# A change to a kernel

A Trainium2 kernel in raw Bass for eight cores. Each change is traced through the code before it is run; then its result is given, and at the end why.

## The inputs

From the reference program:

~~~python
D_MODEL = 1024
BATCH = 16
SEQ = 256
DEPTH = 1
DEC_BATCH = 4
DEC_SEQ = 4096
PAST_LEN = 512
GRID_W = 64
N_ATT_HEADS = 8
DIFF_HEAD_DIM = 64
V_HEAD_DIM = 2 * DIFF_HEAD_DIM
QK_WIDTH = N_ATT_HEADS * 2 * DIFF_HEAD_DIM
D_ATT = N_ATT_HEADS * V_HEAD_DIM
D_LRU = 1024
N_LRU_BLOCKS = 8
LRU_BLOCK = D_LRU // N_LRU_BLOCKS
CONV_WIDTH = 4
LRU_C = 8.0
D_MIX = D_ATT + D_LRU
SPLITS = (QK_WIDTH, 2 * QK_WIDTH, 2 * QK_WIDTH + D_ATT, 2 * QK_WIDTH + 2 * D_ATT, 2 * QK_WIDTH + 2 * D_ATT + D_LRU)
D_IN_TOTAL = 2 * QK_WIDTH + 2 * D_ATT + 2 * D_LRU
ROPE_BASE = 10000.0
Q_BLOCK = 128
EPS = 1e-6
def setup_inputs(seed: int = 0) -> dict:
    key = jax.random.key(seed)
    ks = jax.random.split(key, 32)
    f32 = jnp.float32
    nrm = lambda k, s, sc: jax.random.normal(k, s, f32) * sc
    a0 = jax.random.uniform(ks[20], (DEPTH, 2, D_LRU), f32, 0.9, 0.999)
    s0 = a0 ** (1.0 / LRU_C)
    return {
        "x_prompt": nrm(ks[0], (BATCH, SEQ, D_MODEL), 1.0),
        "x_sample": nrm(ks[1], (DEC_BATCH, DEC_SEQ, D_MODEL), 1.0),
        "cache_k": nrm(ks[2], (DEC_BATCH, DEPTH, PAST_LEN, N_ATT_HEADS, 2 * DIFF_HEAD_DIM), 1.0),
        "cache_v": nrm(ks[3], (DEC_BATCH, DEPTH, PAST_LEN, N_ATT_HEADS, V_HEAD_DIM), 1.0),
        "state_lru": nrm(ks[4], (DEC_BATCH, DEPTH, 2, D_LRU), 0.5),
        "c": nrm(ks[5], (DEC_BATCH, D_MODEL), 1.0),
        "c_ctx": nrm(ks[6], (D_MODEL,), 1.0),
        "w_ada": nrm(ks[7], (DEPTH, D_MODEL, 3 * D_MODEL), 0.5 * D_MODEL ** -0.5),
        "b_ada": nrm(ks[8], (DEPTH, 3 * D_MODEL), 0.02),
        "g_pre": 1.0 + nrm(ks[9], (DEPTH, D_MODEL), 0.02),
        "w_in": nrm(ks[10], (DEPTH, D_MODEL, D_IN_TOTAL), D_MODEL ** -0.5),
        "lambda_q1": nrm(ks[11], (DEPTH, DIFF_HEAD_DIM), 0.1),
        "lambda_k1": nrm(ks[12], (DEPTH, DIFF_HEAD_DIM), 0.1),
        "lambda_q2": nrm(ks[13], (DEPTH, DIFF_HEAD_DIM), 0.1),
        "lambda_k2": nrm(ks[14], (DEPTH, DIFF_HEAD_DIM), 0.1),
        "g_subln": 1.0 + nrm(ks[15], (DEPTH, V_HEAD_DIM), 0.02),
        "conv_w": nrm(ks[16], (DEPTH, CONV_WIDTH, D_LRU), CONV_WIDTH ** -0.5),
        "conv_b": nrm(ks[17], (DEPTH, D_LRU), 0.02),
        "w_rgate": nrm(ks[18], (DEPTH, 2, N_LRU_BLOCKS, LRU_BLOCK, LRU_BLOCK), LRU_BLOCK ** -0.5),
        "b_rgate": nrm(ks[19], (DEPTH, 2, D_LRU), 0.02),
        "w_igate": nrm(ks[21], (DEPTH, 2, N_LRU_BLOCKS, LRU_BLOCK, LRU_BLOCK), LRU_BLOCK ** -0.5),
        "b_igate": nrm(ks[22], (DEPTH, 2, D_LRU), 0.02),
        "lru_lambda": jnp.log(s0) - jnp.log1p(-s0),
        "w_out": nrm(ks[23], (DEPTH, D_MIX, D_MODEL), D_MIX ** -0.5),
        "g_post": 1.0 + nrm(ks[24], (DEPTH, D_MODEL), 0.02),
    }
~~~

## The kernel

This version passes the check below. Parts that the changes do not touch are left out, as marked.

~~~python
import contextlib
import numpy as np
import concourse.bass as bass
import concourse.mybir as mybir
from concourse.bass_utils import run_bass_kernel_spmd
F32 = mybir.dt.float32
BF16 = mybir.dt.bfloat16
AF = mybir.ActivationFunctionType
ALU = mybir.AluOpType
AX = mybir.AxisListType
NCORES = 8
T_S = 4096
T_OWN = 2048
T_P = 512
NTOK = T_OWN + T_P
EPS = 1e-6
LAM_INIT = 0.2
NH = 8
NJ = 8
NU = 146
# ... lines 21 to 32 left out
def job_end(h, p):
    return NU * h + (p if p < 2 else 2 + 18 * (p - 1) - 1)
def pair_end(h, b):
    return job_end(h, 2 * b + 1)
# ... lines 37 to 43 stand in the diff
          ("X", 0, 52), ("C", 1, 55), ("C", 0, 58), ("R", 6, 64), ("I", 6, 65), ("R", 7, 67), ("I", 7, 68), ("R", 8, 70), ("I", 8, 71),
          ("X", 8, 74), ("LG", 0, 79), ("R", 9, 85), ("I", 9, 86), ("R", 10, 88), ("I", 10, 89), ("R", 11, 91), ("I", 11, 92),
          ("C", 8, 94), ("LG", 1, 98), ("R", 12, 106), ("I", 12, 107), ("R", 13, 109), ("I", 13, 110), ("LG", 2, 103),
          ("LG", 3, 114), ("LG", 4, 122)]
def plan_fill():
    want = []
    for h in range(NH):
        base = NU * h
        def put(at, kind, n):
            want.append((base + at, len(want), kind, h, n))
        for g in range(4):
            at = (-104, -70, -33, 13)[g]
# ... lines 56 to 61 left out
        put(-19, "CK", 0)
        for g in range(8):
            put(-18 + 3 * g, "K", g)
# ... lines 65 to 74 stand in the diff
    for at, _, kind, h, n in want:
        if at > slot:
            slot, used = int(np.ceil(at)), 0.0
        cap = 1.2 if slot - at < 5 else 2.4
        if slot >= 0 and used > 0 and used + COST[kind] > cap + 0.9:
            slot, used = slot + 1, 0.0
# ... lines 81 to 84 left out
FILL, FILL_SLOT = plan_fill()
NF = len(FILL)
FIDX = {f: k for k, f in enumerate(FILL)}
ROPES = [f for f in FILL if f[0] in ("K", "Q")]
RIDX = {f: r for r, f in enumerate(ROPES)}
SWAP = {"K": "KS", "Q": "QS", "KS": "K", "QS": "Q"}
# ... lines 91 to 102 stand in the diff
            e = job_end(h, p)
            put("DVE", e, "avs", h, p)
        for p in range(NJOB):
            e = job_end(h, p)
            late = 5 if p < 2 else 1
# ... lines 108 to 117 stand in the diff
        if kind in ("KS", "QS"):
            put("POOL", s + 1, "rope", h, (kind, n))
# ... lines 120 to 138 left out
        if kind == "LG":
            put("DVE", s + 1, "gate_path", h, n)
            piece = 13 if n == 4 else PIECE[G_ORDER[n], 0]
            q = [i for i, b in enumerate(BATCHES) if piece in b][0]
            ready = slot_of("I", h, BATCHES[q][-1]) + 8 + BATCHES[q].index(piece)
# ... lines 144 to 150 stand in the diff
        if kind == "C" and n == 8 and h + 1 < NJ:
            put("DVE", s + 2, "taps", h + 1, 0)
        if kind == "X" and n == 8 and h + 1 < NJ:
            put("POOL", s + 1, "load_wx", h + 1, 0)
# ... lines 155 to 162 left out
    for h in range(NH):
        for b in range(5):
            e = pair_end(h, b) + (5 if b == 0 else 1)
            put("DVE", e + 1, "squares", h, b)
            put("POOL", e + 1, "rstd", h, b)
            put("DVE", e + 4, "apply", h, b)
    for h in range(1, NH):
# ... lines 170 to 178 stand in the diff
    a = list(ap2.ap)
    return bass.AP(ap2.tensor, ap2.offset, [a[0], [0, n]] + a[1:])
def build_program():
    nc = bass.Bass("TRN2", target_bir_lowering=False)
    def din(name, shape, dt=F32):
        return nc.dram_tensor(name, list(shape), dt, kind="ExternalInput").ap()
    def dout(name, shape):
        return nc.dram_tensor(name, list(shape), F32, kind="ExternalOutput").ap()
    xs = din("xs", [T_S, 1024])
    xp = din("xp", [T_P, 1024])
# ... lines 189 to 207 left out
    y_s = dout("y_s", [T_OWN, 1024])
    y_p = dout("y_p", [T_P, 1024])
# ... lines 210 to 212 left out
    mix_d = nc.dram_tensor("mix_d", [2048, NTOK], BF16, kind="Internal").ap()
    gs_d = nc.dram_tensor("gs_d", [128, 2048], F32, kind="Internal").ap()
    place = [(nc.sbuf_base + 31) // 32 * 32]
    def sb(name, free, dt):
        n = int(np.prod(free))
        nb = (n * (4 if dt == F32 else 2) + 31) // 32 * 32
        assert place[0] + nb <= nc.sbuf_usable_end, (name, place[0], nb)
        ap = nc.alloc_sbuf_tensor_at(name, [128, n], dt, offset=place[0]).ap()
        place[0] += nb
        if len(free) == 2:
            ap = ap.rearrange("p (a b) -> p a b", a=free[0])
        elif len(free) == 3:
            ap = ap.rearrange("p (a b c) -> p a b c", a=free[0], b=free[1])
        return ap
# ... lines 227 to 230 left out
    gs = sb("gs", [128], F32)
# ... lines 232 to 236 left out
    nhalf = sb("nhalf", [4], F32)
# ... lines 238 to 254 left out
    gatt = [sb("gatt%d" % i, [4, 128], F32) for i in range(2)]
# ... lines 256 to 261 left out
    o_j = sb("o_j", [4, 128], F32)
# ... lines 263 to 265 left out
    ss_j = sb("ss_j", [4], F32)
    vr_j = sb("vr_j", [4], F32)
# ... lines 268 to 273 stand in the diff
    ub = [sb("ub%d" % i, [512], BF16) for i in range(4)]
    Aset = [sb("A%d" % i, [512], F32) for i in range(NSET)]
    Iset = [sb("I%d" % i, [512], F32) for i in range(NSET)]
    Mset = [sb("M%d" % i, [512], F32) for i in range(NSET)]
    hf = [sb("hf%d" % i, [512], F32) for i in range(2)]
# ... lines 279 to 284 stand in the diff
    csb = sb("csb", [8, 2, 128], F32)
# ... lines 286 to 294 left out
    xt = [sb("xt%d" % i, [1024], F32) for i in range(6)]
# ... lines 296 to 309 stand in the diff
    PV = nc.alloc_psum_tensor("ps_av", [128, 2, 512], F32).ap()
    PF = nc.alloc_psum_tensor("ps_f", [128, 2, 512], F32).ap()
    def bank(i):
        return PS[:, i, :] if i < 4 else (PV[:, i - 4, :] if i < 6 else PF[:, i - 6, :])
    def bank_bf(i):
        return bank(i).bitcast(BF16)
    def fbank(k):
        return PF[:, k % 2, :]
# ... lines 318 to 340 left out
    wout_v = w_out.rearrange("(c p) n -> p c n", p=128)
    mixd_v = mix_d.rearrange("(c p) t -> p c t", p=128)
# ... lines 343 to 346 left out
    with contextlib.ExitStack() as st:
        def sem(name):
            return st.enter_context(nc.semaphore(name))
# ... lines 350 to 371 left out
        s_pe_fill = sem("pe_fill")
        s_evac = [sem("evac%d" % i) for i in range(2)]
# ... lines 374 to 382 left out
        s_a_gt = sem("a_gt")
        s_p_gg = sem("p_gg")
        s_pe_S = sem("pe_S")
        s_a_E = sem("a_E")
# ... lines 387 to 397 left out
        s_d_mix = sem("d_mix")
# ... lines 399 to 412 left out
        s_v_lo = sem("v_lo")
# ... lines 414 to 436 stand in the diff
        def sync_program(e):
            for t_, d_ in ((cs_t.rearrange("p a b -> p (a b)"), cs_d), (bss, bada_ss), (gpre_t, gpre_c), (bg_t, bada_g),
                           (gpo_t, gpost_r), (lam_t.rearrange("p a b -> p (a b)"), lam_v), (gs, gsub_r),
                           (lvec.rearrange("p a b -> p (a b)"), lru_vec)):
                e.dma_start(out=t_, in_=d_).then_inc(s_d_par, 16)
            for ti in range(36):
                if ti >= 6:
                    e.wait_ge(s_v_xn, ti - 5)
                src = xs[ti * 128:(ti + 1) * 128, :] if ti < 32 else xp[(ti - 32) * 128:(ti - 31) * 128, :]
                e.dma_start(out=xt[ti % 6], in_=src).then_inc(s_d_xt[ti % 6], 16)
# ... lines 447 to 454 left out
            e.dma_start(out=gs_d, in_=Gs0.rearrange("p a b -> p (a b)")).then_inc(s_d_gs, 16)
            e.wait_ge(s_d_gs, 16)
            border(e, 1)
            def mix_store(h, b):
                t0 = T_OWN if b == 0 else (b - 1) * 512
                read_out(e, "MT", h, b)
                e.dma_start(out=mix_d[h * 128:(h + 1) * 128, t0:t0 + 512], in_=mixo).then_inc(s_d_mix, 16)
# ... lines 462 to 465 left out
            def lru_store(j, n):
                c = G_ORDER[n]
# ... lines 468 to 511 stand in the diff
        def pool_program(e):
            e.memset(ident, 0.0).then_inc(s_p_ident, 1)
            e.wait_ge(s_p_ident, 1)
            e.affine_select(out=ident, in_=ident, pattern=[[-1, 128]], compare_op=ALU.not_equal, fill=1.0, base=0,
                            channel_multiplier=1).then_inc(s_p_ident, 1)
            e.memset(zero_c, 0.0).then_inc(s_p_ones, 1)
            e.memset(nhalf, -0.5).then_inc(s_p_ones, 1)
            e.memset(vh[:, :, 128:130], 1.0).then_inc(s_p_ones, 1)
            e.memset(vp[:, :, 128:130], 1.0).then_inc(s_p_ones, 1)
            def load_wq(h):
                if h > 0:
                    e.wait_ge(s_pe_fill, max(FIDX[f] for f in FILL if f[1] == h - 1 and f[0] in ("Q", "K", "V", "PK", "PQ", "PT")) + 1)
                e.dma_start(out=wq, in_=wqkv_v[h], max_dma_last_dim=4096).then_inc(s_d_wq, 16)
            def load_wga(h):
                if h > 0:
                    written(e, "G", h - 1, 4)
                e.dma_start(out=wga, in_=wga_v[h], max_dma_last_dim=4096).then_inc(s_d_wga, 16)
            def load_wx(j):
                if j > 0:
                    written(e, "X", j - 1, 8)
                e.dma_start(out=wx, in_=wx_v[j], max_dma_last_dim=4096).then_inc(s_d_wx, 16)
# ... lines 533 to 548 left out
            for pi in range(12):
# ... lines 550 to 552 left out
                if pi == 7:
                    e.dma_start(out=pmat, in_=pmat_d, max_dma_last_dim=4096).then_inc(s_d_pmat, 16)
# ... lines 555 to 563 left out
            def rope_add(kind, h, g):
                r = RIDX[SWAP[kind], h, g]
                read_out(e, kind, h, g)
                if h > 0:
                    if kind == "KS":
                        e.wait_ge(s_pe_S, NU * (h - 1) + 2 + 18 * 7 + 3 + 2 * g + 1)
                    else:
                        e.wait_ge(s_pe_S, NU * (h - 1) + 2 + 18 * (2 * g + 2))
                dst = qT[:, g * 512:(g + 1) * 512] if kind == "QS" else kT[:, 512 + g * 512:512 + (g + 1) * 512]
                e.tensor_tensor(dst, rt1, rt2, ALU.add).then_inc(s_p_rope, 1)
# ... lines 574 to 580 stand in the diff
                if n > 0:
                    e.wait_ge(s_p_rs, n)
                e.tensor_scalar(vr_j, ss_j, 1.0 / 128, EPS, ALU.mult, ALU.add).then_inc(s_p_vr, 1)
# ... lines 584 to 586 left out
                e.tensor_tensor(rs_j, vr_j, nhalf, ALU.pow).then_inc(s_p_rs, 1)
# ... lines 588 to 596 left out
            def gate_square(j, s):
                k = NDC * j + s
                e.wait_ge(s_a_ex, k + 1)
# ... lines 600 to 605 stand in the diff
                    e.wait_ge(s_v_st, 4 * (j + 1))
                    e.tensor_tensor(hf[0], hf[0], hf[1], ALU.add).then_inc(s_p_hs, 1)
                else:
                    e.wait_ge(s_v_sc, NDC * j + PIECE[c, 0] + 1)
                    e.tensor_tensor(hb[c], hf[c % 2], hb[c], ALU.add).then_inc(s_p_hs, 1)
            e.wait_ge(s_p_ones, 4)
            for U in range(U_MIN, U_MAX):
                for step, h, n in STEPS["POOL"].get(U, []):
# ... lines 614 to 635 left out
                    elif step == "load_ck":
# ... lines 637 to 658 stand in the diff
            def mod_shift_scale(pi):
# ... lines 660 to 673 left out
            def h_transposes(g, i):
                ti = 4 * g + i
                pb = (g % 2) * 4
# ... lines 677 to 749 left out
            def rope_swap(k, kind, h, g):
                read_out(e, SWAP[kind], h, g)
                mm(fbank(k), pmat, qb, True, True).then_inc(s_pe_fill, 1)
            def cache_k(k, h):
# ... lines 754 to 756 left out
                x.then_inc(s_pe_fill, 1)
            def mix_transposes(k, h, b):
# ... lines 759 to 761 left out
                x.then_inc(s_pe_fill, 1)
            def lru_conv(k, j, c):
# ... lines 764 to 768 left out
                else:
                    for s in range(2):
                        for tp in range(5):
                            x = mm(fbank(k)[:, s * 256:(s + 1) * 256], wD[:, tp, :], xl[:, 4100 + s * 260 + tp:4100 + s * 260 + tp + 256],
                                   tp == 0 and s == 0, tp == 4, True)
                x.then_inc(s_pe_fill, 1)
            def lru_gate(k, j, s, which):
# ... lines 776 to 781 stand in the diff
                if kind in ("Q", "K", "PQ", "PK"):
                    e.wait_ge(s_d_wq, 16 * (h + 1))
                    project(k, wq[:, :, 0:128] if "Q" in kind else wq[:, :, 128:256], 8 if "P" in kind else n)
                elif kind in ("QS", "KS"):
                    rope_swap(k, kind, h, n)
                elif kind == "V":
                    e.wait_ge(s_d_wq, 16 * (h + 1))
                    project_tiles(k, wq[:, :, 256:384], [slice(i * 128, (i + 1) * 128) for i in range(4 * n, 4 * n + 4)], 128)
                elif kind == "PT":
                    e.wait_ge(s_d_wq, 16 * (h + 1))
                    project_tiles(k, wq[:, :, 128:384], [own_tokens(0, i) for i in (2 * n, 2 * n + 1)], 256)
                elif kind == "G":
                    e.wait_ge(s_d_wga, 16 * (h + 1))
                    project_tiles(k, wga, [own_tokens(n, i) for i in range(4)], 128)
                elif kind == "CK":
                    cache_k(k, h)
                elif kind == "MT":
                    mix_transposes(k, h, n)
                elif kind == "X":
                    e.wait_ge(s_d_wx, 16 * (h + 1))
                    project(k, wx, n)
                elif kind == "LG":
                    e.wait_ge(s_d_wgl, 16 * (h + 1))
                    project(k, wgl, G_ORDER[n])
                elif kind == "C":
                    lru_conv(k, h, n)
                elif kind == "R":
                    e.wait_ge(s_d_wt, 16 * (h + 1))
# ... lines 810 to 826 stand in the diff
                if 0 <= U + 2 < NU * NH:
# ... lines 828 to 842 stand in the diff
            e.wait_ge(s_d_par, 128)
            act(cs_a, cs_t, AF.Tanh, 0.5).then_inc(s_a_cs, 1)
# ... lines 845 to 849 left out
            def square_sum(ti):
# ... lines 851 to 853 left out
                e.activation(out=xn[ti % 4], in_=xt[ti % 6], func=AF.Square, scale=1.0, bias=0.0,
                             accum_out=ssq[:, ti:ti + 1]).then_inc(s_a_ssq, 1)
                e.wait_ge(s_a_ssq, ti + 1)
                act(ssq[:, ti:ti + 1], ssq[:, ti:ti + 1], AF.Sqrt, 1.0 / 1024, EPS).then_inc(s_a_rt, 1)
            def modulate(g):
                j = 0 if g < 8 else 1
                pb = (g % 2) * 4
# ... lines 861 to 871 left out
            def weights(U):
                e.wait_ge(s_pe_S, U + 1)
                if U >= 3:
                    e.wait_ge(s_pe_AV, U - 2)
                b = 2 * (U % 2)
                act(Et[U % 3].rearrange("p a b -> p (a b)"), PS[:, b:b + 2, :].rearrange("p a b -> p (a b)"), AF.Exp, 0.125).then_inc(s_a_E, 1)
# ... lines 878 to 886 stand in the diff
                f = FIDX["R", j, s]
                written(e, "R", j, s)
                if k >= NSET:
                    e.wait_ge(s_v_sc, k - NSET + 1)
                act(Aset[k % NSET], fbank(f), AF.Tanh, 0.5, lcon[:, j, d:d + 1]).then_inc(s_evac[f % 2], 1)
            def lru_i(j, s):
# ... lines 893 to 896 left out
                act(Iset[k % NSET], fbank(f), AF.Tanh, 0.5, lcon[:, j, 2 + d:3 + d]).then_inc(s_evac[f % 2], 1)
                read_out(e, "R", j, s)
                act(Aset[k % NSET], Aset[k % NSET], AF.Exp, lcon[:, j, 4 + d:5 + d], lcon[:, j, 4 + d:5 + d]).then_inc(s_a_ex, 1)
            def roots(j, q):
                for s in BATCHES[q]:
                    k = NDC * j + s
                    e.wait_ge(s_p_M, k + 1)
                    act(Mset[k % NSET], Mset[k % NSET], AF.Sqrt, -1.0, 1.0).then_inc(s_a_sq, 1)
            def lru_gate_tanh(j, n):
# ... lines 906 to 911 stand in the diff
                for step, h, n in STEPS["ACT"].get(U, []):
                    if step == "G":
                        gate_tanh(h, n)
                    elif step == "R":
                        lru_r(h, n)
                    elif step == "I":
                        lru_i(h, n)
                    elif step == "LG":
# ... lines 920 to 932 stand in the diff
            e.wait_ge(s_v_cs, 1)
            e.tensor_scalar(cs_a, cs_a, 0.5, None, ALU.mult).then_inc(s_v_cs, 1)
            e.wait_ge(s_v_cs, 2)
            e.tensor_copy(csb, bcast_last(cs_a.rearrange("p a b -> p (a b)"), 128).rearrange("p (a b) c -> p a b c", a=8)).then_inc(s_v_cs, 1)
            e.tensor_tensor(lam_p, lam_t[:, 0:2, :], lam_t[:, 2:4, :], ALU.mult).then_inc(s_v_lam, 1)
            e.wait_ge(s_v_lam, 1)
            e.tensor_reduce(small[:, 0:2], lam_p, AX.X, ALU.add).then_inc(s_v_lam, 1)
# ... lines 940 to 942 left out
            e.tensor_scalar(nlam[:, 0:1], small[:, 4:5], LAM_INIT, -1.0, ALU.add, ALU.mult).then_inc(s_v_lam, 1)
# ... lines 944 to 948 left out
            def normalise(ti):
                e.wait_ge(s_a_rt, ti + 1)
                e.reciprocal(rstd[:, ti:ti + 1], ssq[:, ti:ti + 1]).then_inc(s_v_rc, 1)
                e.wait_ge(s_v_rc, ti + 1)
                e.tensor_scalar(xn[ti % 4], xt[ti % 6], rstd[:, ti:ti + 1], None, ALU.mult).then_inc(s_v_xn, 1)
            def modulate(g):
                j = 0 if g < 8 else 1
                pb = (g % 2) * 4
# ... lines 957 to 1001 left out
            def take_prompt(kind, h):
                k = FIDX[kind, h, 0]
                written(e, kind, h, 0)
                if h > 0:
                    e.wait_ge(s_pe_S, NU * (h - 1) + 2)
                e.tensor_copy(kTp if kind == "PK" else qTp, fbank(k)).then_inc(s_evac[k % 2], 1)
            def take_prompt_kv(h, n):
# ... lines 1009 to 1014 left out
                if h > 0:
                    e.wait_ge(s_pe_AV, NU * (h - 1) + 2)
                e.tensor_copy(nk_st, kv[:, :, 0:128])
                e.tensor_copy(nv_st, kv[:, :, 128:256])
                e.tensor_copy(vp[:, 2 * n:2 * n + 2, 0:128], kv[:, :, 128:256]).then_inc(s_evac[k % 2], 1)
            def take_cache_k(h):
                k = FIDX["CK", h, 0]
                written(e, "CK", h, 0)
                if h > 0:
                    e.wait_ge(s_pe_S, NU * (h - 1) + 2 + 18 * 7 + 2)
                e.tensor_copy(kT[:, 0:512], fbank(k).bitcast(BF16)[:, 0:512]).then_inc(s_evac[k % 2], 1)
            def gate(h, b):
# ... lines 1027 to 1033 stand in the diff
                e.wait_ge(s_pe_AV, job_end(h, p) + 1)
                if n >= 2:
                    e.wait_ge(s_v_o, 2 * (n - 1))
                e.tensor_copy(avs[n % 2].rearrange("p (a b) c -> p a (b c)", a=2), PV[:, :, 0:258]).then_inc(s_v_avs, 1)
            def finish_job(h, p):
# ... lines 1039 to 1046 left out
                e.reciprocal(rden, a_[:, :, 128]).then_inc(s_v_rd, 1)
                e.wait_ge(s_v_rd, n + 1)
                e.tensor_scalar(rden[:, 2:4], rden[:, 2:4], nlam[:, 0:1], None, ALU.mult).then_inc(s_v_rd2, 1)
                for qs in range(2):
                    e.tensor_scalar(a_[:, qs, 0:128], a_[:, qs, 0:128], rden[:, qs:qs + 1], None, ALU.mult).then_inc(s_v_o1, 1)
                e.wait_ge(s_v_rd2, n + 1)
                for qs in range(2):
                    e.wait_ge(s_v_o1, 2 * n + qs + 1)
                    e.scalar_tensor_tensor(o_j[:, 2 * (p % 2) + qs, :], a_[:, 2 + qs, 0:128], rden[:, 2 + qs:3 + qs], a_[:, qs, 0:128],
                                           ALU.mult, ALU.add).then_inc(s_v_o, 1)
            def sub_squares(h, b):
# ... lines 1058 to 1061 left out
                e.tensor_tensor(osq, o_j, o_j, ALU.mult).then_inc(s_v_osq, 1)
# ... lines 1063 to 1065 left out
                e.tensor_reduce(ss_j, osq, AX.X, ALU.add).then_inc(s_v_ss, 1)
            def sub_apply(h, b):
                n = 5 * h + b
                e.wait_ge(s_p_rs, n + 1)
                e.wait_ge(s_p_gg, n + 1)
# ... lines 1071 to 1085 stand in the diff
                for tp in range(5):
                    x = e.tensor_scalar(wD[:, tp, :], ident, lvec[:, j, tp:tp + 1], None, ALU.mult)
                x.then_inc(s_v_wD, 1)
            def take_x(j, c):
# ... lines 1090 to 1095 left out
                if c < 8:
                    e.tensor_copy(xl[:, 2 + c * 512:2 + (c + 1) * 512], fbank(k)).then_inc(s_evac[k % 2], 1)
                else:
                    e.tensor_copy(xl[:, 4100:4620].rearrange("p (a b) -> p a b", a=2)[:, :, 2:258],
                                  fbank(k).rearrange("p (a b) -> p a b", a=2)).then_inc(s_evac[k % 2], 1)
# ... lines 1101 to 1115 left out
            def scan(j, s):
# ... lines 1117 to 1127 left out
                if c == 8:
                    e.wait_ge(s_p_hs, 5 * j + 3 + d)
                    for q in range(2):
                        sl = slice(q * 256, (q + 1) * 256)
# ... lines 1132 to 1136 left out
                elif d == 0:
# ... lines 1138 to 1140 left out
                    e.tensor_tensor_scan(hf[c % 2], A_, I_, init, ALU.mult, ALU.add).then_inc(s_v_sc, 1)
                else:
                    init = lcon[:, j, 7:8] if c == 7 else hb[(c + 1) % 4][:, 0:1]
                    e.tensor_tensor_scan(hb[c % 4][:, ::-1], A_[:, ::-1], I_[:, ::-1], init, ALU.mult, ALU.add).then_inc(s_v_sc, 1)
            def prompt_states(j):
                e.wait_ge(s_v_sc, NDC * j + 14)
                for q in range(2):
                    e.tensor_scalar(st_out[:, j, 2 * q:2 * q + 1], hf[0][:, q * 256 + 255:q * 256 + 256], 0.5, None, ALU.mult).then_inc(s_v_st, 1)
                    e.tensor_scalar(st_out[:, j, 2 * q + 1:2 * q + 2], hf[1][:, q * 256:q * 256 + 1], 0.5, None, ALU.mult).then_inc(s_v_st, 1)
            def gate_path(j, n):
                k = FIDX["LG", j, n]
                e.wait_ge(s_a_gg, 5 * j + n + 1)
                e.scalar_tensor_tensor(sg, sg, 1.0, fbank(k), ALU.add, ALU.mult).then_inc(s_evac[k % 2], 1)
            def lru_out(j, n):
                q = 5 * j + n
                c = G_ORDER[n]
                e.wait_ge(s_p_hs, q + 1)
                read_out(e, "LG", j, n)
# ... lines 1159 to 1174 stand in the diff
                    if step == "avs":
                        take_job(h, n)
# ... lines 1177 to 1192 left out
                    elif step == "CK":
                        take_cache_k(h)
# ... lines 1195 to 1202 stand in the diff
                        take_x(h, n)
                    elif step == "C":
# ... lines 1205 to 1210 left out
                        prompt_states(h)
                    elif step == "gate_path":
# ... lines 1213 to 1223 stand in the diff
        block.scalar(scalar_program)
        block.vector(vector_program)
# ... lines 1226 to 1243 left out
def kernel(x_prompt, x_sample, cache_k, cache_v, state_lru, c, c_ctx, w_ada, b_ada, g_pre, w_in,
# ... lines 1245 to 1282 left out
    for core in range(NCORES):
# ... lines 1284 to 1286 left out
        xs = x_sample[b][::-1] if rev else x_sample[b]
# ... lines 1288 to 1340 left out
~~~

## The check

Each version is built for the chip and then run in the instruction-level simulator with its race detector on. The run must end, and the outputs must be finite and agree with the reference within bounds. A version can fail by a data race, a semaphore race, a deadlock, NaN or inf, wrong values, a read of memory that it has not written, or a refusal by the build. The simulator fills memory that was never written with NaN and refuses most reads of bytes that still belong to an earlier tile.

## Change 1, to the kernel above

~~~diff
--- before.py
+++ after.py
@@ -37,7 +37,11 @@
 def uslot(c):
     return 0 if c == 8 else c % 4
 COST = {"K": 1.75, "Q": 1.75, "X": 1.75, "LG": 1.75, "PK": 1.75, "PQ": 1.75, "V": 1.85, "G": 1.85, "PT": 1.8, "C": 1.1,
-        "KS": 0.3, "QS": 0.3, "R": 0.3, "I": 0.3, "MT": 0.3, "CK": 0.3}
+        "KS": 0.3, "QS": 0.3, "R": 0.3, "I": 0.3, "MT": 0.3, "CK": 0.3, "O": 3.8}
+LRU_FIRST = -36
+LRU_STRIDE = 125
+OUT_TILES = [16, 17, 18, 19] + list(range(16))
+LAST = NU * (NH - 1)
 LRU_AT = [("X", 7, 0), ("X", 6, 3), ("C", 7, 6), ("X", 5, 8), ("C", 6, 11), ("R", 0, 12), ("I", 0, 13), ("X", 4, 15), ("C", 5, 17),
           ("R", 1, 18), ("I", 1, 19), ("R", 2, 21), ("I", 2, 22), ("X", 3, 24), ("C", 4, 27), ("X", 2, 30), ("C", 3, 33),
           ("R", 3, 38), ("I", 3, 39), ("R", 4, 41), ("I", 4, 42), ("X", 1, 44), ("C", 2, 47), ("R", 5, 49), ("I", 5, 50),
@@ -65,10 +69,14 @@
             put(-18 + 3 * g + 2, "KS", g)
             put(-15 + 3 * g, "V", g)
         for b in range(5):
-            put((-8, 16, 50, 84, 118)[b], "G", b)
+            put((-8, 16, 50, 84, 118)[b] if h < NH - 1 else -40 + 3 * b, "G", b)
             put(pair_end(0, b) + (8 if b else 12), "MT", b)
         for kind, n, at in LRU_AT:
-            put(2 + 1.1 * at, kind, n)
+            want.append((LRU_FIRST + LRU_STRIDE * h + 1.02 * at, len(want), kind, h, n))
+    for i in range(20):
+        for hc in range(2):
+            at = 38 + 3.375 * (2 * i + hc) if i < 16 else NU + 8 + i
+            want.append((LAST + at, len(want), "O", i, hc))
     want.sort()
     order, slots = [], []
     slot, used = int(want[0][0]), 0.0
@@ -91,12 +99,13 @@
 HT_USERS = ("K", "Q", "V", "PK", "PQ", "PT", "G", "X", "LG")
 HT_DONE = max(k for k, f in enumerate(FILL) if f[0] in HT_USERS) + 1
 U_MIN = min(FILL_SLOT[0], -2)
-U_MAX = NU * NH + 14
+U_MAX = NU * NH + 46
 def slot_of(kind, h, n):
     return FILL_SLOT[FIDX[kind, h, n]]
 def plan_steps():
     at = {e: {} for e in ("ACT", "DVE", "POOL", "SP")}
     def put(e, slot, step, h, n):
+        assert slot < U_MAX
         at[e].setdefault(slot, []).append((step, h, n))
     for h in range(NH):
         for p in range(NJOB):
@@ -108,10 +117,21 @@
             put("DVE", e + late, "finish", h, p)
     for k, (kind, h, n) in enumerate(FILL):
         s = FILL_SLOT[k]
-        if kind in ("G", "R", "I", "LG"):
+        if kind in ("G", "R", "I", "LG", "O"):
             put("ACT", s, kind, h, n)
         else:
             put("DVE", s, kind, h, n)
+        if kind == "O":
+            put("DVE", s, kind, h, n)
+            if n == 0:
+                put("SP", s - 8, "rows", h, 0)
+            else:
+                put("POOL", s + 1, "out_rstd", h, 0)
+                put("DVE", s + 2, "out_scale", h, 0)
+                put("POOL", s + 2, "out_add", h, 0)
+                put("SP", s + 3, "out_store", h, 0)
+                if h % 4 == 3 and h < 12:
+                    put("SP", s + 1, "load_mix", 0, h // 4 + 2)
         if kind == "G":
             put("DVE", s + 1, "gate", h, n)
             put("POOL", s + 2, "gate_scale", h, n)
@@ -144,7 +164,7 @@
             out = max(s + 2, ready)
             put("DVE", out, "lru_out", h, n)
             put("SP", out + 1, "lru_store", h, n)
-        if kind == "MT":
+        if kind == "MT" and h < NH - 1:
             put("SP", s + 1, "mix_store", h, n)
         if kind == "PT":
             put("SP", s + 1, "kv_store", h, n)
@@ -170,9 +190,12 @@
         done = max(slot_of(*f) for f in FILL if f[1] == h - 1 and f[0] in ("Q", "K", "V", "PK", "PQ", "PT"))
         put("POOL", done + 1, "load_wq", h, 0)
         put("POOL", NU * (h - 1) + 131, "load_cv", h, 0)
+    put("POOL", WO_SLOT, "load_wO", 0, 0)
+    put("SP", FILL_SLOT[HT_DONE - 1] + 1, "load_last", 0, 0)
     return at
+WO_SLOT = LRU_FIRST + LRU_STRIDE * NH + 4
 STEPS = plan_steps()
-OUT_TILES = [16, 17, 18, 19] + list(range(16))
+assert min(slot_of("G", NH - 1, b) for b in range(5)) > WO_SLOT
 def bcast_last(ap2, n):
     return bass.AP(ap2.tensor, ap2.offset, list(ap2.ap) + [[0, n]])
 def bcast_mid(ap2, n):
@@ -268,6 +291,7 @@
     rs_j = sb("rs_j", [4], F32)
     att_b = sb("att_b", [4, 128], BF16)
     mixo = sb("mixo", [512], BF16)
+    lru_place = place[0]
     xl = sb("xl", [T_S + 4 + 2 * 260], BF16)
     wD = sb("wD", [5, 128], BF16)
     uf = [sb("uf%d" % i, [512], F32) for i in range(4)]
@@ -279,6 +303,7 @@
     hb = [sb("hb%d" % i, [512], F32) for i in range(4)]
     sg = sb("sg", [512], F32)
     lru_b = sb("lru_b", [512], BF16)
+    after_lru = place[0]
     place[0] = shared
     cs_t = sb("cs_t", [8, 2], F32)
     cs_a = sb("cs_a", [8, 2], F32)
@@ -296,14 +321,19 @@
     xn = [sb("xn%d" % i, [1024], BF16) for i in range(4)]
     ssq = sb("ssq", [40], F32)
     rstd = sb("rstd", [40], F32)
+    place[0] = lru_place
+    wO = sb("wO", [16, 1024], BF16)
+    gat7 = [sb("gat7_%d" % i, [4, 128], F32) for i in range(5)]
+    mix7 = [sb("mix7_%d" % i, [512], BF16) for i in range(2)]
+    junk = sb("junk", [512], BF16)
+    ss_e = sb("ss_e", [20, 2], F32)
+    vr_e = sb("vr_e", [20], F32)
+    rs_e = sb("rs_e", [20], F32)
+    assert place[0] <= after_lru
     place[0] = ht_place
-    wO = sb("wO", [16, 1024], BF16)
-    mt = [sb("mt%d" % i, [16, 128], BF16) for i in range(2)]
-    xr = [sb("xr%d" % i, [1024], F32) for i in range(2)]
-    yt = [sb("yt%d" % i, [1024], F32) for i in range(2)]
-    junk2 = sb("junk2", [1024], BF16)
-    ss_e = sb("ss_e", [20], F32)
-    rs_e = sb("rs_e", [20], F32)
+    mt = [sb("mt%d" % i, [15, 512], BF16) for i in range(2)]
+    xr = [sb("xr%d" % i, [1024], F32) for i in range(4)]
+    yt = [sb("yt%d" % i, [1024], F32) for i in range(4)]
     Gs = sb("Gs", [2, 1024], F32)
     assert place[0] <= after_hT
     PS = nc.alloc_psum_tensor("ps_s", [128, 4, 512], F32).ap()
@@ -414,23 +444,24 @@
         s_d_lo = sem("d_lo")
         s_v_st = sem("v_st")
         s_d_nst = sem("d_nst")
-        s_d_wO = [sem("d_wO%d" % i) for i in range(4)]
+        s_d_wO = sem("d_wO")
         s_d_Gs = sem("d_Gs")
         s_d_mt = [sem("d_mt%d" % i) for i in range(2)]
-        s_d_xr = [sem("d_xr%d" % i) for i in range(2)]
-        s_pe_o = sem("pe_o")
+        s_d_xr = [sem("d_xr%d" % i) for i in range(4)]
         s_a_so = sem("a_so")
-        s_a_ro = sem("a_ro")
-        s_v_ro = sem("v_ro")
+        s_p_ve = sem("p_ve")
+        s_p_ro = sem("p_ro")
         s_v_yt = sem("v_yt")
         s_p_yt = sem("p_yt")
-        s_d_y = [sem("d_y%d" % i) for i in range(2)]
+        s_d_y = [sem("d_y%d" % i) for i in range(4)]
         block = st.enter_context(nc.Block())
         def border(e, k):
             e.drain().then_inc(s_bar, 1)
             e.wait_ge(s_bar, 5 * k)
         def written(e, kind, h, n):
             e.wait_ge(s_pe_fill, FIDX[kind, h, n] + 1)
+        def gate_of(h, b):
+            return gat7[b] if h == NH - 1 else gatt[(5 * h + b) % 2]
         def read_out(e, kind, h, n):
             k = FIDX[kind, h, n]
             e.wait_ge(s_evac[k % 2], k // 2 + 1)
@@ -468,44 +499,53 @@
                 t0 = T_OWN if c == 8 else c * 512
                 e.wait_ge(s_v_lo, 5 * j + n + 1)
                 e.dma_start(out=mix_d[(8 + j) * 128:(9 + j) * 128, t0:t0 + 512], in_=lru_b).then_inc(s_d_lo, 16)
+            def rows_of(dst, i):
+                t = OUT_TILES[i]
+                return dst[0][t * 128:(t + 1) * 128, :] if t < 16 else dst[1][(t - 16) * 128:(t - 15) * 128, :]
             def load_rows(i):
-                t = OUT_TILES[i]
-                sl = i % 2
-                src = xs[t * 128:(t + 1) * 128, :] if t < 16 else xp[(t - 16) * 128:(t - 15) * 128, :]
-                if i >= 2:
-                    e.wait_ge(s_p_yt, i - 1)
-                e.dma_start(out=xr[sl], in_=src).then_inc(s_d_xr[sl], 16)
-            def load_mix(i):
-                t = OUT_TILES[i]
-                sl = i % 2
-                if i >= 2:
-                    e.wait_ge(s_pe_o, i - 1)
-                e.wait_ge(s_d_mix, 16 * (5 * (NH - 1) + 1 + (0 if t >= 16 else 1 + t // 4)))
-                e.dma_start(out=mt[sl], in_=mixd_v[:, :, t * 128:(t + 1) * 128]).then_inc(s_d_mt[sl], 16)
+                if i == 0:
+                    e.wait_ge(s_pe_fill, HT_DONE)
+                if i >= 4:
+                    e.wait_ge(s_p_yt, i - 3)
+                e.dma_start(out=xr[i % 4], in_=rows_of((xs, xp), i)).then_inc(s_d_xr[i % 4], 16)
+            def load_mix(b):
+                t0 = T_OWN if b == 0 else (b - 1) * 512
+                if b >= 2:
+                    written(e, "O", 4 * (b - 2) + 3, 1)
+                e.dma_start(out=mt[b % 2][:, 0:7, :], in_=mixd_v[:, 0:7, t0:t0 + 512]).then_inc(s_d_mt[b % 2], 16)
+                e.dma_start(out=mt[b % 2][:, 7:15, :], in_=mixd_v[:, 8:16, t0:t0 + 512]).then_inc(s_d_mt[b % 2], 16)
+            def load_last():
+                e.wait_ge(s_pe_fill, HT_DONE)
+                e.wait_ge(s_d_lo, 16 * 5 * NJ)
+                e.wait_ge(s_d_mix, 16 * 5 * (NH - 1))
+                load_mix(0)
+                load_mix(1)
+                e.dma_start(out=Gs.rearrange("p a b -> p (a b)"), in_=gs_d).then_inc(s_d_Gs, 16)
+            def out_store(i):
+                e.wait_ge(s_p_yt, i + 1)
+                e.dma_start(out=rows_of((y_s, y_p), i), in_=yt[i % 4]).then_inc(s_d_y[i % 4], 16)
             for U in range(U_MIN, U_MAX):
                 for step, h, n in STEPS["SP"].get(U, []):
                     if step == "table":
                         load_table(n)
                     elif step == "mix_store":
-                        if (h, n) == (NH - 1, 4):
-                            continue
                         mix_store(h, n)
                     elif step == "kv_store":
                         kv_store(h, n)
                     elif step == "lru_store":
                         lru_store(h, n)
+                    elif step == "load_last":
+                        load_last()
+                    elif step == "load_mix":
+                        load_mix(n)
+                    elif step == "rows":
+                        load_rows(h)
+                    elif step == "out_store":
+                        out_store(h)
             e.wait_ge(s_v_st, 4 * NJ)
             e.dma_start(out=nst, in_=st_out.rearrange("p a b -> p (a b)")).then_inc(s_d_nst, 16)
-            e.wait_ge(s_pe_fill, HT_DONE)
-            e.dma_start(out=Gs.rearrange("p a b -> p (a b)"), in_=gs_d).then_inc(s_d_Gs, 16)
-            e.wait_ge(s_d_lo, 16 * 5 * NJ)
-            for i in range(2):
-                load_rows(i)
-                load_mix(i)
-            mix_store(NH - 1, 4)
-            for i in range(2, 20):
-                load_rows(i)
-                load_mix(i)
+            for i in range(4):
+                e.wait_ge(s_d_y[i], 16 * 5)
             e.wait_ge(s_d_nst, 16)
             e.wait_ge(s_d_nk, 16 * 2 * NH)
             e.wait_ge(s_d_nv, 16 * 2 * NH)
@@ -574,7 +614,8 @@
             def gate_scale(h, b):
                 n = 5 * h + b
                 read_out(e, "G", h, b)
-                e.tensor_tensor(gatt[n % 2], gatt[n % 2], bcast_mid(gs, 4), ALU.mult).then_inc(s_p_gg, 1)
+                ga = gate_of(h, b)
+                e.tensor_tensor(ga, ga, bcast_mid(gs, 4), ALU.mult).then_inc(s_p_gg, 1)
             def sub_rstd(h, b):
                 n = 5 * h + b
                 e.wait_ge(s_v_ss, n + 1)
@@ -600,6 +641,23 @@
                 if k >= NSET:
                     e.wait_ge(s_v_im, k - NSET + 1)
                 e.tensor_tensor(Mset[k % NSET], Aset[k % NSET], Aset[k % NSET], ALU.mult).then_inc(s_p_M, 1)
+            def load_wO():
+                e.wait_ge(s_v_lo, 5 * NJ)
+                e.wait_ge(s_d_lo, 16 * 5 * NJ)
+                for c4 in range(4):
+                    e.dma_start(out=wO[:, c4 * 4:(c4 + 1) * 4, :], in_=wout_v[:, c4 * 4:(c4 + 1) * 4, :],
+                                max_dma_last_dim=4096).then_inc(s_d_wO, 16)
+            def out_rstd(i):
+                e.wait_ge(s_a_so, 2 * i + 2)
+                e.tensor_tensor(vr_e[:, i:i + 1], ss_e[:, i, 0:1], ss_e[:, i, 1:2], ALU.add).then_inc(s_p_ve, 1)
+                e.wait_ge(s_p_ve, 2 * i + 1)
+                e.tensor_scalar(vr_e[:, i:i + 1], vr_e[:, i:i + 1], 1.0 / 1024, EPS, ALU.mult, ALU.add).then_inc(s_p_ve, 1)
+                e.wait_ge(s_p_ve, 2 * i + 2)
+                e.tensor_tensor(rs_e[:, i:i + 1], vr_e[:, i:i + 1], nhalf[:, 0:1], ALU.pow).then_inc(s_p_ro, 1)
+            def out_add(i):
+                e.wait_ge(s_v_yt, i + 1)
+                e.wait_ge(s_d_xr[i % 4], 16 * (i // 4 + 1))
+                e.tensor_tensor(yt[i % 4], yt[i % 4], xr[i % 4], ALU.add).then_inc(s_p_yt, 1)
             def add_states(j, n):
                 c = G_ORDER[n]
                 if c == 8:
@@ -637,22 +695,12 @@
                         load_ck(h)
                     elif step == "load_cv":
                         load_cv(h)
-                if U == FILL_SLOT[HT_DONE - 1] + 1:
-                    e.wait_ge(s_pe_fill, HT_DONE)
-                    for c4 in range(4):
-                        e.dma_start(out=wO[:, c4 * 4:(c4 + 1) * 4, :], in_=wout_v[:, c4 * 4:(c4 + 1) * 4, :],
-                                    max_dma_last_dim=4096).then_inc(s_d_wO[c4], 16)
-            for i in range(20):
-                sl = i % 2
-                t = OUT_TILES[i]
-                e.wait_ge(s_v_yt, i + 1)
-                e.wait_ge(s_d_xr[sl], 16 * (i // 2 + 1))
-                e.tensor_tensor(yt[sl], yt[sl], xr[sl], ALU.add).then_inc(s_p_yt, 1)
-                e.wait_ge(s_p_yt, i + 1)
-                dst = y_s[t * 128:(t + 1) * 128, :] if t < 16 else y_p[(t - 16) * 128:(t - 15) * 128, :]
-                e.dma_start(out=dst, in_=yt[sl]).then_inc(s_d_y[sl], 16)
-            e.wait_ge(s_d_y[0], 160)
-            e.wait_ge(s_d_y[1], 160)
+                    elif step == "load_wO":
+                        load_wO()
+                    elif step == "out_rstd":
+                        out_rstd(h)
+                    elif step == "out_add":
+                        out_add(h)
         def tensor_program(e):
             def mm(out, lhsT, rhs, start, stop, skip=False):
                 return e.matmul(out, lhsT=lhsT, rhs=rhs, start=start, stop=stop, skip_group_check=skip)
@@ -776,6 +824,15 @@
                 c, d = DC[s]
                 e.wait_ge(s_p_ub, 9 * j + C_ORDER.index(c) + 1)
                 mm(fbank(k), wt[:, 2 * d + which, :], ub[uslot(c)], True, True).then_inc(s_pe_fill, 1)
+            def project_out(k, i, hc):
+                b, tile = divmod(i, 4)
+                cols = slice(tile * 128, (tile + 1) * 128)
+                e.wait_ge(s_d_mt[b % 2], 32 * (b // 2 + 1))
+                e.wait_ge(s_d_wO, 64)
+                for c in range(15):
+                    mm(fbank(k), mt[b % 2][:, c, cols], wO[:, c if c < 7 else c + 1, hc * 512:(hc + 1) * 512], c == 0, False)
+                read_out(e, "MT", NH - 1, b)
+                mm(fbank(k), mix7[b % 2][:, cols], wO[:, 7, hc * 512:(hc + 1) * 512], False, True).then_inc(s_pe_fill, 1)
             def fill(k):
                 kind, h, n = FILL[k]
                 bank_free(k)
@@ -810,17 +867,8 @@
                     lru_gate(k, h, n, 0)
                 elif kind == "I":
                     lru_gate(k, h, n, 1)
-            def project_out(i):
-                sl = i % 2
-                e.wait_ge(s_d_mt[sl], 16 * (i // 2 + 1))
-                if i >= 2:
-                    e.wait_ge(s_v_yt, i - 1)
-                for hc in range(2):
-                    for c in range(16):
-                        if i == 0 and hc == 0 and c % 4 == 0:
-                            e.wait_ge(s_d_wO[c // 4], 16)
-                        x = mm(bank(2 * sl + hc), mt[sl][:, c, :], wO[:, c, hc * 512:(hc + 1) * 512], c == 0, c == 15)
-                x.then_inc(s_pe_o, 1)
+                elif kind == "O":
+                    project_out(k, h, n)
             e.wait_ge(s_d_pmat, 16)
             k = 0
             for U in range(U_MIN, U_MAX):
@@ -828,15 +876,9 @@
                     scores(U + 2)
                 if 0 <= U < NU * NH:
                     values(U)
-                while k < NF - 1 and FILL_SLOT[k] == U:
+                while k < NF and FILL_SLOT[k] == U:
                     fill(k)
                     k += 1
-            e.wait_ge(s_a_E, NU * NH)
-            project_out(0)
-            project_out(1)
-            fill(NF - 1)
-            for i in range(2, 20):
-                project_out(i)
         def scalar_program(e):
             def act(out, in_, func, scale=1.0, bias=0.0):
                 return e.activation(out=out, in_=in_, func=func, scale=scale, bias=bias)
@@ -878,9 +920,11 @@
             def gate_tanh(h, b):
                 n = 5 * h + b
                 written(e, "G", h, b)
-                if n >= 2:
+                if h == NH - 1:
+                    e.wait_ge(s_d_lo, 16 * 5 * NJ)
+                elif n >= 2:
                     e.wait_ge(s_v_att, n - 1)
-                act(gatt[n % 2].rearrange("p a b -> p (a b)"), fbank(FIDX["G", h, b]), AF.Tanh, 0.5).then_inc(s_a_gt, 1)
+                act(gate_of(h, b).rearrange("p a b -> p (a b)"), fbank(FIDX["G", h, b]), AF.Tanh, 0.5).then_inc(s_a_gt, 1)
             def lru_r(j, s):
                 c, d = DC[s]
                 k = NDC * j + s
@@ -906,6 +950,10 @@
                 written(e, "LG", j, n)
                 e.wait_ge(s_v_lo, 5 * j + n)
                 act(sg, fbank(FIDX["LG", j, n]), AF.Tanh, 0.5).then_inc(s_a_gg, 1)
+            def out_squares(i, hc):
+                written(e, "O", i, hc)
+                e.activation(out=junk, in_=fbank(FIDX["O", i, hc]), func=AF.Square, scale=1.0, bias=0.0,
+                             accum_out=ss_e[:, i, hc:hc + 1]).then_inc(s_a_so, 1)
             for U in range(U_MIN, U_MAX):
                 if 0 <= U + 2 < NU * NH:
                     weights(U + 2)
@@ -920,13 +968,8 @@
                         lru_gate_tanh(h, n)
                     elif step == "roots":
                         roots(h, n)
-            for i in range(20):
-                pb = (i % 2) * 2
-                e.wait_ge(s_pe_o, i + 1)
-                pso = PS[:, pb:pb + 2, :].rearrange("p a b -> p (a b)")
-                e.activation(out=junk2, in_=pso, func=AF.Square, scale=1.0, bias=0.0, accum_out=ss_e[:, i:i + 1]).then_inc(s_a_so, 1)
-                e.wait_ge(s_a_so, i + 1)
-                act(ss_e[:, i:i + 1], ss_e[:, i:i + 1], AF.Sqrt, 1.0 / 1024, EPS).then_inc(s_a_ro, 1)
+                    elif step == "O":
+                        out_squares(h, n)
         def vector_program(e):
             e.wait_ge(s_a_cs, 1)
             e.scalar_tensor_tensor(cs_a, cs_a, 1.0, cs_t, ALU.add, ALU.mult).then_inc(s_v_cs, 1)
@@ -1027,7 +1070,7 @@
                 k = FIDX["G", h, b]
                 n = 5 * h + b
                 e.wait_ge(s_a_gt, n + 1)
-                ga = gatt[n % 2].rearrange("p a b -> p (a b)")
+                ga = gate_of(h, b).rearrange("p a b -> p (a b)")
                 e.scalar_tensor_tensor(ga, ga, 1.0, fbank(k), ALU.add, ALU.mult).then_inc(s_evac[k % 2], 1)
             def take_job(h, p):
                 n = NJOB * h + p
@@ -1071,15 +1114,17 @@
                 if n > 0:
                     written(e, "MT", (n - 1) // 5, (n - 1) % 5)
                 for i in range(4):
-                    x = e.scalar_tensor_tensor(att_b[:, i, :], o_j[:, i, :], rs_j[:, i:i + 1], gatt[n % 2][:, i, :], ALU.mult, ALU.mult)
+                    x = e.scalar_tensor_tensor(att_b[:, i, :], o_j[:, i, :], rs_j[:, i:i + 1], gate_of(h, b)[:, i, :], ALU.mult, ALU.mult)
                 x.then_inc(s_v_att, 1)
             def take_mix(h, b):
                 n = 5 * h + b
                 k = FIDX["MT", h, b]
                 written(e, "MT", h, b)
-                if n > 0:
+                if h == NH - 1 and b >= 2:
+                    written(e, "O", 4 * (b - 2) + 3, 1)
+                elif h < NH - 1 and n > 0:
                     e.wait_ge(s_d_mix, 16 * n)
-                e.tensor_copy(mixo, fbank(k).bitcast(BF16)[:, 0:512]).then_inc(s_evac[k % 2], 1)
+                e.tensor_copy(mix7[b % 2] if h == NH - 1 else mixo, fbank(k).bitcast(BF16)[:, 0:512]).then_inc(s_evac[k % 2], 1)
             def taps(j):
                 if j > 0:
                     written(e, "C", j - 1, 8)
@@ -1159,16 +1204,20 @@
                 if q > 0:
                     e.wait_ge(s_d_lo, 16 * q)
                 e.scalar_tensor_tensor(lru_b, hf[0] if c == 8 else hb[c], 0.25, sg, ALU.mult, ALU.mult).then_inc(s_v_lo, 1)
-            def project_out(i):
-                sl = i % 2
+            def take_out(i, hc):
+                k = FIDX["O", i, hc]
+                e.wait_ge(s_a_so, 2 * i + hc + 1)
+                if i >= 4:
+                    e.wait_ge(s_d_y[i % 4], 16 * (i // 4))
+                e.tensor_copy(yt[i % 4][:, hc * 512:(hc + 1) * 512], fbank(k)).then_inc(s_evac[k % 2], 1)
+            def out_scale(i):
                 j = 0 if OUT_TILES[i] < 16 else 1
-                e.wait_ge(s_a_ro, i + 1)
-                e.reciprocal(rs_e[:, i:i + 1], ss_e[:, i:i + 1]).then_inc(s_v_ro, 1)
-                e.wait_ge(s_v_ro, i + 1)
-                if i >= 2:
-                    e.wait_ge(s_d_y[sl], 16 * (i // 2))
-                pso = PS[:, 2 * sl:2 * sl + 2, :].rearrange("p a b -> p (a b)")
-                e.scalar_tensor_tensor(yt[sl], pso, rs_e[:, i:i + 1], Gs[:, j, :], ALU.mult, ALU.mult).then_inc(s_v_yt, 1)
+                e.wait_ge(s_p_ro, i + 1)
+                read_out(e, "O", i, 0)
+                read_out(e, "O", i, 1)
+                if i == 0:
+                    e.wait_ge(s_d_Gs, 16)
+                e.scalar_tensor_tensor(yt[i % 4], yt[i % 4], rs_e[:, i:i + 1], Gs[:, j, :], ALU.mult, ALU.mult).then_inc(s_v_yt, 1)
             taps(0)
             for U in range(U_MIN, U_MAX):
                 for step, h, n in STEPS["DVE"].get(U, []):
@@ -1195,8 +1244,11 @@
                     elif step == "gate":
                         gate(h, n)
                     elif step == "MT":
-                        if (h, n) != (NH - 1, 4):
-                            take_mix(h, n)
+                        take_mix(h, n)
+                    elif step == "O":
+                        take_out(h, n)
+                    elif step == "out_scale":
+                        out_scale(h)
                     elif step == "taps":
                         taps(h)
                     elif step == "X":
@@ -1213,11 +1265,6 @@
                         gate_path(h, n)
                     elif step == "lru_out":
                         lru_out(h, n)
-            e.wait_ge(s_d_Gs, 16)
-            project_out(0)
-            take_mix(NH - 1, 4)
-            for i in range(1, 20):
-                project_out(i)
         block.sync(sync_program)
         block.gpsimd(pool_program)
         block.tensor(tensor_program)
~~~

### Trace

1. The diff in order, with what each part touches.
 - Plan constants: cost of "O", `LRU_FIRST`, `LRU_STRIDE`, `LAST`. LRU fills now sit at -36 + 125h + 1.02·at.
 - `plan_fill`: "G" of the last head moves to `-40 + 3 * b`; forty "O" fills are added.
 - `plan_steps`: new ACT, DVE, POOL and SP steps for "O"; the `mix_store` of head 7 is dropped; `load_wO` and `load_last` are added; `U_MAX` grows by 32 slots.
 - SBUF: `wO`, `gat7`, `mix7`, `junk`, `ss_e`, `vr_e`, `rs_e` go over the LRU buffers; `mt`, `xr`, `yt`, `Gs` go over hT.
 - Semaphores: one `s_d_wO`; four each of `s_d_xr` and `s_d_y`; `s_p_ve` and `s_p_ro` are new.
 - SP: `load_rows`, `load_mix`, `load_last`, `out_store`. POOL: `gate_scale`, `load_wO`, `out_rstd`, `out_add`. PE: `project_out` as a fill. ACT: `gate_tanh`, `out_squares`. DVE: `sub_apply`, `take_mix`, `take_out`, `out_scale`. The tail loops go.

2. Space over the LRU. `wO` is 16·1024·2 = 32768 bytes, `gat7` 5·2048 = 10240, `mix7` 2048, `junk` 1024, and `ss_e`, `vr_e`, `rs_e` 160 + 96 + 96. The sum is 46432. The LRU side, without the sets, is 9248 + 1280 + 8192 + 4096 + 4096 + 8192 + 2048 + 1024 = 38176, plus 6144 per set. Two sets already exceed the need, so `assert place[0] <= after_lru` holds for any `NSET` of at least 2.

3. Space over hT. `mt` is 2·15360 = 30720, `xr` 16384, `yt` 16384, `Gs` 8192: 71680. The allocation of hT is left out. The 36 token tiles of 128 by 1024 in BF16 would need 8·4608·2 = 73728, which leaves 2048. The exact bound stands on an unseen line.

4. Slot limits at build. The last "O" is wanted at 1022 + 146 + 8 + 19 = 1195. At cost 3.8 each takes a slot alone, so the eight wanted from 1192 on end near 1199 or 1200, and `out_store` three later. `U_MAX` is 1168 + 46 = 1214, so `assert slot < U_MAX` holds. `WO_SLOT` is -36 + 1000 + 4 = 968, and the last head's first "G" is wanted at 1022 - 40 = 982, so that assertion holds too.

5. Does anything still use the LRU bytes when `wO` arrives? `load_wO` waits for `s_v_lo` at 40 and `s_d_lo` at 640: all forty `lru_out` steps and their stores. `prompt_states` is ahead of those through `s_v_st` and `s_p_hs`. `gate_tanh` of head 7 waits for `s_d_lo` at 640 before writing `gat7`. Bytes are handed over in order.

6. Order of the LRU fills at the new stride. LG 4 of block j is wanted at -36 + 125j + 124.4, and the first X of j + 1 at -36 + 125j + 125, so blocks stay in order. `load_wx` of j + 1 follows X 8 of j, at about 75 in the block. No inversion arises here.

7. Order of the "G" fills, by hand, since each head uses the single buffer `wga`.
 - Head 5, base 730: its fifth "G" is at 848. Head 6, base 876: 868, 892, 926, 960, 994. Head 6's first follows head 5's last.
 - Head 7, base 1022, by `-40 + 3 * b`: 982, 985, 988, 991, 994.
 - `want.sort()` orders by the wanted slot. So G(7,0) at 982, G(7,1), G(7,2) and G(7,3) at 991 all precede G(6,4) at 994. At the tie, G(7,4) has the later insertion count and follows G(6,4).
 - The placement loop raises `slot` while walking the sorted list; what is printed of it moves fills later but never past one another.

8. Can the weights of head 7 be in `wga` when G(7,0) issues? PE executes `e.wait_ge(s_d_wga, 16 * (h + 1))`, which is 128 for h = 7. Each `load_wga` adds 16, so 128 needs the eighth load, `load_wga(7)`. That function begins:
   `if h > 0: written(e, "G", h - 1, 4)`
 which waits for `s_pe_fill` at `FIDX["G", 6, 4] + 1`. The POOL step that calls it is in left-out lines, but this wait is inside the function, so its slot does not matter.

9. Can PE reach G(6,4) without passing G(7,0)? `while k < NF and FILL_SLOT[k] == U: fill(k); k += 1` issues fills in index order on one engine, and each fill adds one to `s_pe_fill`. By step 7, FIDX of G(7,0) is below FIDX of G(6,4). With PE stopped at the wait inside G(7,0), the count is at most FIDX[G,7,0], less than FIDX[G,6,4] + 1. POOL waits for that count and PE waits for POOL's DMA. No other printed increment feeds `s_d_wga`. The cycle closes on every schedule. The hang guide in the Trainium skill names this form: an unsatisfiable set of semaphore waits.

10. Did the former plan have this? G(7,0) was at 1022 - 8 = 1014, twenty after 994. The inversion is created by the moved slots alone. The counts share it: `gate` waits `s_a_gt` for `n + 1` with n = 5h + b, so for G(7,0) it wants 36 while only 34 tanh results precede it. That gives a second obstacle of the same kind.

11. Could POOL stop earlier, at `load_wO` in slot 968? It needs all forty `lru_out` steps, and those need `add_states` on POOL. The last I of block 7 is wanted at 839 + 112.2 = 951, and `ready` is about eight to ten slots later. LG 4 is wanted near 963, so `lru_out` falls near 966. The slot of `add_states` is in left-out lines, so this stays open; a failure there would also be a hang.

12. Remaining places, briefly.
 - `out_rstd` runs on POOL with SBUF operands only, its `s_p_ve` counts 2i + 1 and 2i + 2 agree with its two increments, and its input waits for `s_a_so` at 2i + 2.
 - `take_out` waits for `out_squares` through `s_a_so`, so ACT and DVE do not read one bank together.
 - `load_mix(b)` for b ≥ 2 waits for O(4(b-2)+3, 1), the last reader of that `mt` half. `project_out` wants 32·(b//2 + 1), two DMAs of 16 per load, which agrees.
 - `load_rows(4)` waits for `s_p_yt` at 1, the add that last read `xr[0]`.
 - `Gs` waits for `s_d_Gs`.

13. Weighing. Accesses over the reused buffers close on visible waits, and the build assertions that can be formed hold. The inversion of steps 7 to 9 is certain: PE should stop at G(7,0) near slot 982, before any "O" runs, with POOL waiting on a fill queued behind it. A hang is forecast.

Verdict before the run: it deadlocks (chance of passing: 3 in 100).

### Result

The version deadlocked.

~~~text
DeadlockException: Deadlock detected!
simulate(): machine quiescent with 5 timeline(s) still parked — deadlock:
  Core 0: DVE waits for ACT, ACT waits for PE, PE waits for PL, PL waits for DVE.
  Core 0: DVE is stuck at I-37997 (EventSemaphore, just before kernel.py:1074): a_gt (Sem141) is 34 and must be >= 36. ACT I-32713 (Activation, kernel.py:884) would add 1, but comes 2 instructions after I-32711, where ACT is stuck; 5 more instructions would add to it.
  Core 0: ACT is stuck at I-32711 (EventSemaphore, just before kernel.py:884): pe_fill (Sem128) is 742 and must be >= 743. PE I-24272 (Matmult, kernel.py:706) would add 1, but comes 32 instructions after I-24240, where PE is stuck; 81 more instructions would add to it.
  Core 0: PE is stuck at I-24240 (EventSemaphore, just before kernel.py:706): d_wga (Sem132) is 112 and must be >= 128. PL I-2035 (DMACopy, kernel.py:568) would add 16, but comes 18 instructions after I-2017, where PL is stuck.
  Core 0: PL is stuck at I-2017 (EventSemaphore, just before kernel.py:618): evac0 (Sem129) is 371 and must be >= 372. DVE I-37998 (TensorScalarPtr, kernel.py:1074) would add 1, but comes 1 instruction after I-37997, where DVE is stuck; 40 more instructions would add to it.
  Core 0: SP is stuck at I-614 (EventSemaphore, just before kernel.py:482): evac0 (Sem129) is 371 and must be >= 374. DVE I-37998 (TensorScalarPtr, kernel.py:1074) would add 1, but comes 1 instruction after I-37997, where DVE is stuck; 40 more instructions would add to it.
~~~

## Trying a fix

Steps 7 to 10 found it. PE holds fill 742, G(7,0), at d_wga 112 of 128; PL reads evac0 371 of 372 for that fill, short of load_wga(7). DVE's a_gt 34 of 36 is step 10's miscount. Head 7's gates must follow G(6,4).

~~~diff
--- before.py
+++ after.py
@@ -70,5 +70,5 @@
             put(-15 + 3 * g, "V", g)
         for b in range(5):
-            put((-8, 16, 50, 84, 118)[b] if h < NH - 1 else -40 + 3 * b, "G", b)
+            put((-8, 16, 50, 84, 118)[b] if h < NH - 1 else -8 + 5 * b, "G", b)
             put(pair_end(0, b) + (8 if b else 12), "MT", b)
         for kind, n, at in LRU_AT:
~~~

Head 7's gates are now wanted at 1014, 1019, 1024, 1029 and 1034, after G(6,4) at 994, so the weight reload and the tanh count follow fill order. The last gate still precedes Q(7,3) at 1035 and the first O at 1060; gat7 holds all five. The risks are crowding among the K and V fills, which could push a fill past its scores, and a fault in the output steps, which no run has reached yet. Chance of passing: 80 in 100.

The patched version failed with a data race.

~~~text
RaceCondition: Single-core race (core 0)
WRITE(junk_149) without proper synchronization with prior op WRITE(junk_149) which is Activation instruction #1823, but this WRITE is only synchronized with Activation instructions through #1822.
Prior Instruction I-33343 : ACT Activation out=[dt.bfloat16@junk_149_set:[[512, 128], [1, 512]], dt.float32@ss_e_150_set+32:[[40, 128], [1, 1]]] in=[dt.float32@ps_f_set:[[1024, 128], [1, 512]], 0, 1, 0] func=ActivationFunctionType.Square  update:S[a_so]++1
Current Instruction I-33345 : ACT Activation out=[dt.bfloat16@junk_149_set:[[512, 128], [1, 512]], dt.float32@ss_e_150_set+33:[[40, 128], [1, 1]]] in=[dt.float32@ps_f_set+512:[[1024, 128], [1, 512]], 0, 1, 0] func=ActivationFunctionType.Square  update:S[a_so]++1
~~~

### A second try, on top of the first

The first fault is gone: the run reaches the output fills, and a second fault that the deadlock hid now shows. In `out_squares`, every Square writes the one buffer `junk`. Columns 32 and 33 of `ss_e` are O(16,0) and O(16,1). The second waits only for its own fill, which likely follows the read of the fill two back, O(15,1), so nothing says the Square of O(16,0) has finished. Up to slot 1165 the Exp in `weights` and PE's scores likely carried that order; the last eight O fills come after them. The change dropped the old loop's `s_a_so` wait. The repair must order each Square after the one before, and `s_a_so` already counts them: 2 * i + hc precede this one.

~~~diff
--- before.py
+++ after.py
@@ -953,4 +953,5 @@
             def out_squares(i, hc):
                 written(e, "O", i, hc)
+                e.wait_ge(s_a_so, 2 * i + hc)
                 e.activation(out=junk, in_=fbank(FIDX["O", i, hc]), func=AF.Square, scale=1.0, bias=0.0,
                              accum_out=ss_e[:, i, hc:hc + 1]).then_inc(s_a_so, 1)
~~~

O fills are planned in order of i, then hc, and ACT takes them in that order, so 2 * i + hc increments are already issued ahead of each wait; the first waits for 0. The wait therefore orders both writes of junk and cannot hang. The copies into yt go to separate halves, and the Pool steps have their own waits. What remains is a fault in the last four tiles or in the final values. Chance of passing: 88 in 100.

The patched version passed the check.

The pass confirms that both patched lines together end the deadlock and the race; the patched version was not run on a chip. The gate spacing was not run to the end without the second wait. That wait ends the race by ordering two writes of `junk`. No printed line reads `junk`, so no output is shown to depend on that order, and for the values the wait may do no more than satisfy the check. The second try names the wrong fill: by the printed positions the fill two back from O(16,1) is MT(7,4), wanted at 1175, and O(15,1) is three back. The bank wait of O(16,1) therefore follows the read of MT(7,4) and says nothing of the Square of O(16,0). Head 7's gates come later than the change asked, still before the first "O".

## Why change 1 failed

The rule for the first fault is from the code: there is one `wga`, its reload waits for the earlier head's last "G" fill, and PE issues fills in list order. What protected it before was the -8, which put G(7,0) at 1014, behind 994. A chip would be harmed: by the Trainium skill's hang guide, unsatisfiable semaphore waits hang a kernel (not run).

The second fault's rule is from the check: two compute writes of the same bytes of an SBUF buffer need an order between them, by a direct wait, a chain of waits or an explicit drain, even on one engine. The former tail loop gave it, since ACT waited for `s_a_so` at `i + 1` before the next Square wrote its scratch. As fills, the Squares lost that wait, and what ordered the earlier ones incidentally did not reach the last tiles.

The trace in hindsight. The forecast was right. Step 7 decided it, with steps 8 and 9. Step 9, "POOL waits for that count": this is false of the run, in which PL waits for the evacuation of G(7,0) and has not reached `load_wga(7)`. Step 13's "with POOL waiting on a fill queued behind it" is false for the same reason. The wait for G(6,4) behind it would close the ring as well (not run). Step 10's "second obstacle" is not shown: ACT stood before the tanh of G(7,0), so a correct count of 35 would have held DVE too. By the printed positions G(7,1) is the next fill, and its tanh would bring the count to 36; the left-out plan lines leave open whether another fill stands between. The result settles the build assertions of steps 2 to 4, where step 3 rested on a left-out bound, and step 11's doubt: PL was past `load_wO`. Step 12's "O" accesses were not reached in this run; the tries reached them, and the patched version passed with them. Step 13's "Accesses over the reused buffers close on visible waits" overlooked `junk`: the `out_squares` of O(16,0) and O(16,1) write it with no wait between them that covers the first Square, and the first try's run reported that race.

To carry over. When fills that share one single-buffered weight tile are moved in a plan sorted by slot, check that every fill of the earlier head still sorts before the first of the next, because the reload waits for the earlier head's last fill and the in-order engine waits for the reload. When a loop is split into planned steps, check also that each write of a shared scratch buffer is still ordered after the write before it, by a wait of its own, by a chain of waits that reaches the last step, or by an explicit drain.
